# A change to a kernel

A Trainium2 kernel in raw Bass. Each change is traced through the code before it is run; then its result is given, and at the end why.

## The inputs

From the reference program:

~~~python
D_MODEL = 2048
BATCH = 1
SEQ = 256
DEPTH = 1
DEC_BATCH = 8
DEC_SEQ = 8
PAST_LEN = 2048
PAGE_SIZE = 128
NORM_EPS = 1e-6
RWKV_HEAD_DIM = 64
RWKV_WIDTH = D_MODEL // 2
RWKV_HEADS = RWKV_WIDTH // RWKV_HEAD_DIM
W_LORA = 96
A_LORA = 96
G_LORA = 256
RWKV_PROJ = 3 * RWKV_WIDTH + W_LORA + A_LORA + G_LORA
RWKV_GN_EPS = 64e-5
V_DIM = 128
MLA_WIDTH = D_MODEL - RWKV_WIDTH
MLA_HEADS = MLA_WIDTH // V_DIM
Q_LORA = 512
KV_LORA = 256
NOPE_DIM = 128
ROPE_DIM = 64
ROPE_THETA = 10000.0
MLA_SCALE = (NOPE_DIM + ROPE_DIM) ** -0.5
Q_BLOCK = 128
IN_PROJ = RWKV_PROJ + Q_LORA + KV_LORA + ROPE_DIM
MIX_WIDTH = RWKV_WIDTH + MLA_WIDTH
MEM_TOKENS = 256
MEM_HEADS = 4
MEM_HEAD_DIM = 128
MEM_WIDTH = MEM_HEADS * MEM_HEAD_DIM
MEM_SCALE = MEM_HEAD_DIM ** -0.5
N_GROUPS = 4
EXPERTS_PER_GROUP = 8
N_EXPERTS = N_GROUPS * EXPERTS_PER_GROUP
TOP_K = 2
EXPERT_FF = 512
MOE_BLOCK = 128
kernel_name = "hymba_rwkv7_mla_hmoe_step"
F32 = jnp.float32
~~~

The reference program's inputs, by name, type and shape:

~~~text
x_prompt: float32 [1, 256, 2048]
x_sample: float32 [8, 8, 2048]
mem_prompt: float32 [1, 256, 2048]
cache_kv_latent: float32 [1, 160, 128, 256]
cache_k_rope: float32 [1, 160, 128, 64]
cache_mem_k: float32 [1, 8, 256, 4, 128]
cache_mem_v: float32 [1, 8, 256, 4, 128]
state_rwkv: float32 [1, 8, 16, 64, 64]
state_rwkv_shift: float32 [1, 8, 3520]
page_table: int32 [8, 16]
ln_mix_g: float32 [1, 2048]
w_in: float32 [1, 2048, 4352]
rwkv_mu: float32 [1, 3520]
rwkv_w0: float32 [1, 1024]
rwkv_w_w2: float32 [1, 96, 1024]
rwkv_a0: float32 [1, 1024]
rwkv_w_a2: float32 [1, 96, 1024]
rwkv_w_g2: float32 [1, 256, 1024]
rwkv_k_k: float32 [1, 1024]
rwkv_k_a: float32 [1, 1024]
rwkv_r_k: float32 [1, 16, 64]
rwkv_gn_g: float32 [1, 1024]
rwkv_gn_b: float32 [1, 1024]
mla_q_norm_g: float32 [1, 512]
mla_w_qb: float32 [1, 512, 1536]
mla_kv_norm_g: float32 [1, 256]
mla_w_kvb: float32 [1, 256, 2048]
w_out: float32 [1, 2048, 2048]
ln_mem_g: float32 [1, 2048]
mem_norm_g: float32 [1, 2048]
w_mq: float32 [1, 2048, 512]
w_mk: float32 [1, 2048, 512]
w_mv: float32 [1, 2048, 512]
w_mo: float32 [1, 512, 2048]
ln_moe_g: float32 [1, 2048]
w_router_c: float32 [1, 2048, 4]
b_router_c: float32 [1, 4]
w_router_f: float32 [1, 2048, 32]
b_router_f: float32 [1, 32]
w_gate: float32 [1, 32, 2048, 512]
w_up: float32 [1, 32, 2048, 512]
w_down: float32 [1, 32, 512, 2048]
final_norm_g: float32 [2048]
~~~

## The kernel

This version passes the check below. Parts that the changes do not touch are left out, as marked.

~~~python
import math
from contextlib import ExitStack
import concourse.bass as bass
import numpy as np
from concourse import mybir
F32 = mybir.dt.float32
I32 = mybir.dt.int32
ALU = mybir.AluOpType
ACT = mybir.ActivationFunctionType
AX = mybir.AxisListType
D = 2048
DT = D // 128
SEQ, NB, ND = 256, 8, 8
TILE = (128, 128, NB * ND)
T = sum(TILE)
# ... lines 16 to 18 left out
QL, KVL, ROPE = 512, 256, 64
IN_PROJ = RPROJ + QL + KVL + ROPE
MH, NOPE, VD = 8, 128, 128
PAGE, NPG, NPHYS = 128, 16, 160
MLA_SCALE = (NOPE + ROPE) ** -0.5
# ... lines 24 to 39 left out
VECTORS = [("mu", 28), ("w0", 8), ("a0", 8), ("k_k", 8), ("k_a", 8), ("r_k", 8), ("gn_g", 8), ("gn_b", 8), ("ln_mix", 16),
           ("q_norm", 4), ("kv_norm", 2), ("ln_mem", 16), ("ln_moe", 16), ("mem_norm", 16)]
VECTOR_AT = {}
# ... lines 43 to 49 stand in the diff
    TABLE_AT[_name] = (sum(n for _, n in TABLES[:len(TABLE_AT)]), _n)
TABLE_W = sum(n for _, n in TABLES)
def tables():
# ... lines 53 to 55 left out
    def put(name, value):
        at, n = TABLE_AT[name]
        out[:value.shape[0], at:at + value.shape[1]] = value
    put("ident", p == q)
# ... lines 60 to 65 stand in the diff
            rot[b + 32 + i, b + i] = -1
            rot[b + i, b + 32 + i] = 1
    put("rot", rot)
    t = np.arange(T)[None, :]
    put("carry", np.where(t < SEQ, t % CH != 0, (t - SEQ) % ND != 0) * np.ones((128, 1)))
    near = p % 64 // CH == q // CH
    put("after64", (near & (p % 64 > q))[:, :64])
    put("lower64", (near & (p // SUB % 2 == 1) & (q // SUB % 2 == 0))[:, :64])
    put("upto64", (near & (p % 64 <= q))[:, :64])
    same = p % 32 // ND == q // ND
    put("after8", (same & (p % 32 > q))[:, :32])
    put("upto8", (same & (p % 32 <= q))[:, :32])
    put("quarter", (p % 64 // SUB == q)[:, :4])
    put("own4", (p % 32 // ND == q)[:, :4])
    put("eye2", (p % 64 == q)[:, :64])
    put("causal", np.where(q <= p, 0.0, NEG))
    inv = np.float32(10000.0) ** (-np.arange(32, dtype=np.float32) / np.float32(32))
    pos = np.concatenate([np.arange(SEQ), np.tile(NPG * PAGE + np.arange(ND), NB)]).astype(np.float32)
    ang = inv[:, None] * pos[None, :]
    put("cos", np.tile(np.cos(ang), (4, 1)))
    put("sin", np.tile(np.sin(ang), (4, 1)))
# ... lines 87 to 93 left out
class Shared:
    def __init__(self):
        self.finished = []
    def semaphore(self, nc, name):
        self.finished.append(nc.alloc_semaphore(name))
        return self.finished[-1]
# ... lines 100 to 104 left out
            def _(pool):
                pool.nop()
# ... lines 107 to 109 left out
    def table(self, name):
        at, n = TABLE_AT[name]
        return self.tables_sb[:, at:at + n]
def load_front(nc, d, S):
    with ExitStack() as ctx:
        sb = lambda n, s, t=F32: ctx.enter_context(nc.sbuf_tensor(n, s, t))
        ps = lambda n, s=(128, 512): ctx.enter_context(nc.psum_tensor(n, list(s), F32))
        sem = lambda n: S.semaphore(nc, n)
# ... lines 118 to 130 left out
        with nc.Block() as block:
            @block.sync
            def _(sp):
                sp.dma_start(S.tables_sb[:, 0:128], d['tables'][:, 0:128]).then_inc(ident_in, 16)
                xp = d['x_prompt'][0].rearrange("(i p) n -> i p n", p=128)
                for i, n in enumerate(TILE):
                    sp.dma_start(x[0:n, i, :], xp[i] if i < 2 else d['x_sample'].rearrange("b t n -> (b t) n")).then_inc(x_in[i], 16)
                for s in range(len(S.raw)):
                    load_in_weights(sp, d, S, s)
                sp.dma_start(S.tables_sb[:, 128:], d['tables'][:, 128:]).then_inc(tables_in, 16)
                sp.wait_ge(tables_in, 16)
            @block.gpsimd
            def _(pool):
                pool.memset(rows[:, :, :], 0.0).then_inc(cleared, 1)
                pool.memset(S.eps[:, :], EPS).then_inc(cleared, 1)
# ... lines 146 to 184 left out
            def _(act):
# ... lines 186 to 195 left out
                def square(i):
# ... lines 197 to 202 left out
                    act.activation(root[0:n, i:i + 1], ss[0:n, i:i + 1], ACT.Sqrt, bias=S.eps[0:n, :], scale=1.0 / D).then_inc(rooted, 1)
# ... lines 204 to 223 left out
            def _(dve):
# ... lines 225 to 231 left out
                def gain(i):
                    n = TILE[i]
                    for q in range(4):
                        dve.wait_ge(turned, 4 * i + q + 1)
                        dve.tensor_tensor(hT[:, 4 * q:4 * q + 4, at[i]:at[i] + n], p_s[(4 * i + q) % 3][:, 0:4 * n].rearrange("p (t n) -> p t n", t=4),
                                          S.vec("ln_mix")[:, 4 * q:4 * q + 4].unsqueeze(2).to_broadcast([128, 4, n]), ALU.mult).then_inc(gained, 1)
# ... lines 238 to 262 left out
def load_in_weights(eng, d, S, s):
    w = d['w_in'][0].rearrange("(t p) n -> p t n", p=128)
    _, c, m = IN_TILES[s]
    eng.dma_start(S.raw[s % RAWS][:, :, 0:m], w[:, :, c:c + m]).then_inc(S.raw_in[s % RAWS], 16)
def project_in(nc, d, S, outs):
    total = len(IN_TILES)
    MIXED = [s for s, (t, _, _) in enumerate(IN_TILES) if t < 28]
    with ExitStack() as ctx:
        sem = lambda n: S.semaphore(nc, "in_" + n)
        sb = lambda n, s, t=F32: ctx.enter_context(nc.sbuf_tensor(n, s, t))
# ... lines 273 to 295 left out
        dst = [S.r[:, t, :] for t in range(8)] + [S.k[:, t, :] for t in range(8)] + [S.v[:, t, :] for t in range(8)] + [xw[:, 1, :], xa[:, :], xw[:, 2, :], xw[:, 3, :]] \
# ... lines 297 to 302 left out
        with nc.Block() as block:
            @block.sync
            def _(sp):
                sp.dma_start(w_w2[:, :], d['rwkv_w_w2'][0]).then_inc(lora_in, 16)
                sp.dma_start(w_a2[:, :], d['rwkv_w_a2'][0]).then_inc(lora_in, 16)
                sp.dma_start(S.xT_dram, S.xT[:, :, :].rearrange("p t n -> p (t n)")).then_inc(parked, 16)
                for s in range(RAWS, total):
                    sp.wait_ge(low, s - RAWS + 1)
                    load_in_weights(sp, d, S, s)
            @block.gpsimd
            def _(pool):
                pool.wait_ge(z_used, 16)
                for e in range(2):
                    pool.memset(E_p[e][:, :, 0], 1.0).then_inc(ones_set, 1)
                    pool.memset(E_s[e][:, :, 0], 1.0).then_inc(ones_set, 1)
            @block.tensor
            def _(pe):
# ... lines 320 to 340 left out
                def sums(j):
# ... lines 342 to 349 left out
                    pe.matmul(p_z[1][:, 0:T], S.table("headsum"), nrm, start=True, stop=True).then_inc(summed, 1)
# ... lines 351 to 387 left out
            def _(act):
# ... lines 389 to 421 left out
                for s, (t, c, m) in enumerate(IN_TILES):
# ... lines 423 to 431 left out
                    elif t % 2 == 0:
                        if t > 28:
                            act.wait_ge(other, t - 28)
                        act.copy(dst[t], bank[0:m, 0:T]).then_inc(other, 1)
# ... lines 436 to 455 left out
            def _(dve):
# ... lines 457 to 467 left out
                def front(j):
# ... lines 469 to 473 left out
                    dve.tensor_tensor_scan(cum[e], S.table("carry"), S.lw[:, j, :], 0.0, ALU.mult, ALU.add).then_inc(cum_made, 1)
# ... lines 475 to 506 left out
                for s, (t, c, m) in enumerate(IN_TILES):
# ... lines 508 to 518 left out
                    elif t % 2:
                        dve.wait_ge(done, s + 1)
                        dve.wait_ge(other, t - 28)
                        dve.tensor_copy(dst[t], bank[0:m, 0:T]).then_inc(other, 1)
# ... lines 523 to 570 left out
def rwkv_heads(nc, d, S, outs, sb):
    with ExitStack() as ctx:
        sem = lambda n: S.semaphore(nc, n)
        ident = S.ident
# ... lines 575 to 577 left out
        S.arena = sb("rw_arena", [128, sum(w for _, w in names)])
        S.at_X, S.at_solve = at["X"], at["solve"]
# ... lines 580 to 606 left out
        S.nn = flat("X", 0, 4096).rearrange("p (c j n) -> p c j n", c=NCH, j=HP)
        assert at["epos"] == at["cum"] + FULL and HP * 336 >= 2560 and at["tmp"] == at["bb"] + FULL and FULL + 1536 == 4096
        S.y = y = S.al
# ... lines 610 to 642 left out
        with nc.Block() as block:
# ... lines 644 to 669 left out
            def _(pool):
# ... lines 671 to 685 left out
                        pool.tensor_tensor(x, x, S.table("upto64").rearrange("p (z t) -> p z t", z=2).unsqueeze(1).to_broadcast([128, 8, 2, CH]), ALU.mult).then_inc(Rk_masked, 1)
# ... lines 687 to 697 left out
                for u in range(2):
                    js = slice(4 * u, 4 * u + 4)
                    pool.tensor_tensor(mts[:, js, :, 0:64], eye.to_broadcast([128, 4, NB, 64]), eall[:, js, 1, :].unsqueeze(3).to_broadcast([128, 4, NB, 64]), ALU.mult).then_inc(mts_eye, 1)
# ... lines 701 to 709 left out
            def _(pe):
# ... lines 711 to 934 left out
                def centre(p):
# ... lines 936 to 940 left out
                    pe.matmul(B(("cen", p))[:, :], S.table("centre"), piece(y, p), start=True, stop=True).then_inc(filled, 1)
# ... lines 942 to 983 left out
            def _(act):
# ... lines 985 to 998 left out
                def expand(x_exp, f):
                    for b in range(4):
                        act.activation(x_exp[:, :, b, 0:64], WS[f][:, :, 0:64], ACT.Copy, scale=S.table("own4")[:, b:b + 1]).then_inc(exp_made, 1)
# ... lines 1002 to 1080 left out
            def _(dve):
# ... lines 1082 to 1086 left out
                dve.tensor_tensor(AkS.rearrange("p j (b s) -> p j s b", b=4), inS[:, 1], S.table("after8").rearrange("p (b s) -> p s b", b=4).unsqueeze(1).to_broadcast([128, HP, 8, 4]), ALU.mult)
# ... lines 1088 to 1104 left out
                        done(dve.tensor_tensor(Ak[:, 8 * n[2]:8 * n[2] + 8, n[1], :].rearrange("p m (z s) -> p m z s", z=2), src.rearrange("p (m f s) -> p f m s", f=2, s=CH)[:, 1].unsqueeze(2).to_broadcast([128, 8, 2, CH]), halves("after64"), ALU.mult))
# ... lines 1106 to 1115 left out
                for t in range(1, SUB):
                    n, w = (6, 8) if t < 8 else (2, SUB)
                    part = prod[:, 0:n * w * w].rearrange("p (b c s) -> p b c s", b=n, c=w)[:, :, 0:t, 0:t]
                    solve(t, Tm[:, 0:n, 0:t, t], Dl[:, 0:n, t, 0:t].unsqueeze(2).to_broadcast([128, n, t, t]), Tm[:, 0:n, 0:t, 0:t], part).then_inc(solved, 1)
# ... lines 1120 to 1135 left out
                dve.tensor_tensor(TNS.rearrange("p j (b t) -> p j b t", b=4), Ts[:, :, 0:HP].rearrange("p c j -> p j c").unsqueeze(2).to_broadcast([128, HP, 4, 8]),
                                  S.table("own4").unsqueeze(1).unsqueeze(3).to_broadcast([128, HP, 4, 8]), ALU.mult).then_inc(tns_made, 1)
# ... lines 1138 to 1233 left out
def mla_project(nc, d, S, outs):
    with ExitStack() as ctx:
        sb = lambda n, s, t=F32: ctx.enter_context(nc.sbuf_tensor(n, s, t))
        ps = lambda n, s=(128, 512): ctx.enter_context(nc.psum_tensor(n, list(s), F32))
        sem = lambda n: S.semaphore(nc, n)
        w_qb = S.w_qb
        w_ukT = sb("w_ukT", [128, MH, KVL]); w_rope = sb("w_rope", [128, MH // 2, 4, 2 * ROPE]); paired = sem("rope_weights_paired")
# ... lines 1241 to 1245 left out
        qb_in = [sem("qb_in_first"), sem("qb_in_rest")]; kvb_in = sem("kvb_in")
        produced = sem("q_produced"); copied = [sem("q_copied_v"), sem("q_copied_a")]; gained = sem("q_gained"); squared = sem("feature_squared"); sums_made = sem("feature_sums_made"); summed = sem("feature_summed"); rooted = sem("feature_rooted")
        inverted = sem("feature_inverted"); turned_by = sem("rope_scaled"); key_steps = sem("key_steps"); latents = sem("latents_made")
# ... lines 1249 to 1254 stand in the diff
            outputs += [("nope", 2 * j), ("nope", 2 * j + 1), ("raw", j)] + ([("uk", g) for g in range(4)] if j == UK_AT else [])
        outputs += [("lat", x) for x in range(2 * MH)]
# ... lines 1257 to 1259 left out
        with nc.Block() as block:
            @block.sync
            def _(sp):
                wide = NOPE + ROPE
                w = d['mla_w_qb'][0].rearrange("(t p) n -> p t n", p=128)
# ... lines 1265 to 1270 stand in the diff
                        dst = outs[2 + o][0, 0, 128 * i:128 * i + 128, :] if i < 2 else outs[8 + o][0].rearrange("b t n -> (b t) n")
                        sp.dma_start(dst, src[0:n, i, :]).then_inc(latents_out, 16)
                sp.wait_ge(latents_out, 96)
            @block.gpsimd
            def _(pool):
# ... lines 1276 to 1281 stand in the diff
                    if k >= 4:
                        pe.wait_ge(copied[by[k - 4]], nth[k - 4])
                def rotate(j):
# ... lines 1285 to 1287 left out
                    pe.matmul(p_rot[(j + 1) % 2][:, 0:T], S.table("rot"), q_raw[:, j, :], start=True, stop=True).then_inc(rotated, 1)
                pe.matmul(p_rot[0][0:64, 0:T], S.table("rot")[0:64, 0:64], S.kr[:, :], start=True, stop=True).then_inc(rotated, 1)
                for x in range(2):
                    pe.wait_ge(sums_made, x + 1)
                    pe.matmul(p_tok[x][:, 0:T], S.table("ones"), sums[:, x, :], start=True, stop=True).then_inc(summed, 1)
                pe.wait_ge(gained, 4)
                pe.wait_ge(qb_in[0], 16)
                for j in range(MH // 2):
# ... lines 1296 to 1320 left out
                    if j == TOK_AT:
# ... lines 1322 to 1324 left out
                        for i, n in enumerate(TILE):
# ... lines 1326 to 1329 left out
                            pe.transpose(p_tok[i % 2][0:n, 256:320], S.kp[:, 128 * i:128 * i + n], S.ident[0:64, 0:64]).then_inc(tok_turned, 1)
# ... lines 1331 to 1339 left out
            def copy_ukT(eng, copy, parity):
                for g in range(4):
                    k = at["uk", g]
                    if by[k] == parity:
                        eng.wait_ge(produced, k + 1)
                        copy(w_ukT[:, 2 * g:2 * g + 2, :].rearrange("p h n -> p (h n)"), bank[k % 4][:, :]).then_inc(copied[parity], 1)
            @block.vector
            def _(dve):
# ... lines 1348 to 1360 left out
                def rope(j):
# ... lines 1362 to 1408 left out
            def _(act):
                for t in range(4):
                    act.activation(S.qn[:, t, :], S.qa[:, t, :], ACT.Copy, scale=gains_q[:, t:t + 1]).then_inc(gained, 1)
                for x, width in enumerate((QL, KVL)):
                    act.wait_ge(summed, x + 1)
                    act.activation(root[:, x, :], p_tok[x][:, 0:T], ACT.Sqrt, bias=S.eps[:, :], scale=1.0 / width).then_inc(rooted, 1)
                for j in range(MH // 2):
                    k = at["raw", j]
                    act.wait_ge(produced, k + 1)
                    act.copy(q_raw[:, j, :], bank[k % 4][:, 0:T]).then_inc(copied[1], 1)
                    if j == UK_AT:
                        copy_ukT(act, act.copy, 1)
                    if j == TOK_AT:
                        for i, n in enumerate(TILE):
                            act.wait_ge(tok_turned, i + 1)
                            act.copy(S.c_tok[0:n, i, :], p_tok[i % 2][0:n, 0:256]).then_inc(tok_copied, 1)
                            act.copy(S.kp_tok[0:n, i, :], p_tok[i % 2][0:n, 256:320]).then_inc(tok_copied, 1)
                for h in range(MH):
                    k = at["lat", 2 * h + 1]
                    act.wait_ge(produced, k + 1)
                    act.copy(S.q_lat[:, 1, h, :], bank[k % 4][:, 0:T]).then_inc(copied[1], 1)
def mla_prompt(nc, d, S):
    with ExitStack() as ctx:
        sb = lambda n, s, t=F32: ctx.enter_context(nc.sbuf_tensor(n, s, t))
        ps = lambda n, s=(128, 1024): ctx.enter_context(nc.psum_tensor(n, list(s), F32))
        sem = lambda n: S.semaphore(nc, n)
        score = sb("score_p", [128, 2, 4, SEQ]); prob = sb("prob_p", [128, 2, 4, SEQ]); probT = sb("probT_p", [128, 4, 2, 128])
        stat = sb("stat_p", [128, 4, 4, 4])
        p_s = [ps("pp_s0"), ps("pp_s1")]; p_t = ps("pp_t"); p_o = ps("pp_o")
        scored = sem("p_scored"); masked = sem("p_masked"); chain = sem("p_chain"); bias = sem("p_bias"); exped = sem("p_exped"); norm = sem("p_norm")
# ... lines 1439 to 1455 stand in the diff
                    i, q = GROUPS[g]
                    w = 128 * (i + 1)
                    if g >= 2:
# ... lines 1459 to 1467 left out
                for g, (i, q) in enumerate(GROUPS):
# ... lines 1469 to 1474 left out
                    for x in range(4):
                        for b in range(i + 1):
                            ins = pe.transpose(p_t[:, 256 * x + 128 * b:256 * x + 128 * b + 128], prob[:, g % 2, x, 128 * b:128 * b + 128], S.ident)
# ... lines 1478 to 1486 left out
                    ins.then_inc(made, 1)
            @block.vector
            def _(dve):
# ... lines 1490 to 1494 left out
                def largest(g):
# ... lines 1496 to 1500 left out
                    dve.tensor_tensor(score[:, g % 2, :, w - 128:w], src[:, :, w - 128:w], S.table("causal").unsqueeze(1).to_broadcast([128, 4, 128]), ALU.add).then_inc(masked, 1)
# ... lines 1502 to 1504 left out
                def normalize(g):
# ... lines 1506 to 1508 left out
                    dve.tensor_tensor(prob[:, g % 2, :, 0:w], prob[:, g % 2, :, 0:w], stat[:, 3, g, :].unsqueeze(2).to_broadcast([128, 4, w]), ALU.mult).then_inc(norm, 1)
                def keep_turned(g):
                    i = GROUPS[g][0]
                    dve.wait_ge(turned, g + 1)
                    if g >= 1:
                        dve.wait_ge(made, g)
                    dve.tensor_copy(probT[:, 0:2, 0:i + 1, :], p_t[:, 0:512].rearrange("p (x b n) -> p x b n", x=2, b=2)[:, :, 0:i + 1, :]).then_inc(tv, 1)
                def keep_out(g):
                    i, q = GROUPS[g]
                    dve.wait_ge(made, g + 1)
# ... lines 1519 to 1529 left out
            def _(act):
                def exponentials(g):
                    w = 128 * (GROUPS[g][0] + 1)
                    act.wait_ge(bias, g + 1)
                    if g >= 2:
                        act.wait_ge(turned, g - 1)
                    for x in range(4):
                        act.activation(prob[:, g % 2, x, 0:w], score[:, g % 2, x, 0:w], ACT.Exp, bias=stat[:, 1, g, x:x + 1], scale=MLA_SCALE,
                                       accum_out=stat[:, 2, g, x:x + 1]).then_inc(exped, 1)
                exponentials(0)
                for g, (i, q) in enumerate(GROUPS):
                    act.wait_ge(turned, g + 1)
                    if g >= 1:
                        act.wait_ge(made, g)
# ... lines 1544 to 1571 stand in the diff
        new = sb("new_scores", [64, 64]); p_new = sb("p_new", [64, 64]); p_newT = sb("p_newT", [64, 64])
        stat = sb("stat_s", [128, 12]); o_rows = sb("o_rows", [128, KVL]); o_sum = sb("o_half", [128, 2, 64])
        p_s = ps("ps_s", (128, 1024)); p_t = [ps("ps_t0"), ps("ps_t1")]; p_n = ps("ps_n"); p_pt = ps("ps_pt", (128, 1024)); p_o = ps("ps_o")
        turned = sem("k_turned"); kept = [sem("k_copied_v"), sem("k_copied_a")]; q_ready = sem("sq_ready"); scored = sem("s_scored"); chain = sem("s_chain"); bias = sem("s_bias")
        exped = sem("s_exped"); p_turned = sem("s_p_turned"); p_v = sem("s_pt_v"); p_a = sem("s_pt_a"); made = sem("s_made"); rows = sem("s_rows"); o_turned = sem("s_o_turned"); stored = sem("s_kept")
# ... lines 1577 to 1583 left out
        def samples(eng, first, body):
            first()
            with eng.Fori(0, NB // NBUF) as it:
                for par in range(NBUF):
                    body(NBUF * it + par, par, it)
            for b in range(NB // NBUF * NBUF, NB):
                body(b, b % NBUF, b // NBUF)
# ... lines 1591 to 1615 stand in the diff
                        else:
                            e, n = keeper(k - 4)
                            pe.wait_ge(kept[e], len(KEEPS[e]) * b + n)
                        if k < 8:
                            for ci in range(2):
                                for x in range(2):
                                    ins = pe.transpose(ring[k % 4][:, 256 * ci + 128 * x:256 * ci + 128 * x + 128], lat[par][:, 2 * k + x, 128 * ci:128 * ci + 128], S.ident)
                        else:
                            pe.nop(nofuse=True)
                            for x in range(4):
                                ins = pe.transpose(ring[k % 4][0:64, 128 * x:128 * x + 128], rope[par][:, 4 * (k - 8) + x, :], S.ident)
# ... lines 1627 to 1635 left out
                def new_keys(b):
                    pe.wait_ge(stored, b)
                    pe.nop(nofuse=True)
# ... lines 1639 to 1641 left out
                def body(b, par, it):
# ... lines 1643 to 1656 left out
                    pe.transpose(p_n[0:64, 64:128], p_new[:, :], S.ident[0:64, 0:64]).then_inc(p_turned, 1)
# ... lines 1658 to 1664 left out
                    pe.matmul(p_o[0:64, 0:KVL], p_newT[:, :], S.c_tok[0:64, 2, :], start=False, stop=True).then_inc(made, 1)
# ... lines 1666 to 1689 left out
                for _ in range(NBUF):
                    pe.nop().then_inc(made, 1)
                samples(pe, first, body)
            def keep(eng, copy, who, b, some):
                for k in KEEPS[who][some]:
                    eng.wait_ge(turned, NI * b + k + 1)
# ... lines 1696 to 1701 left out
            def _(dve):
# ... lines 1703 to 1706 left out
                def body(b, par, it):
# ... lines 1708 to 1735 left out
                    dve.wait_ge(made, NBUF + b + 1)
                    dve.tensor_scalar(o_rows[:, :], p_o[:, 0:KVL], stat[:, 9:10], None, ALU.mult).then_inc(rows, 1)
# ... lines 1738 to 1752 left out
            def _(act):
                def queries(b):
                    act.copy(qs[:, :, :, :].rearrange("p c h t -> p (c h) t"), S.q_lat[:, :, :, bass.ds(SEQ + ND * b, ND)].rearrange("p c h t -> p (c h) t"))
                    act.copy(qps[:, :, :], S.q_pe[:, :, bass.ds(SEQ + ND * b, ND)]).then_inc(q_ready, 1)
                def first():
                    queries(0)
                    keep(act, act.copy, 1, 0, slice(0, None))
                def body(b, par, it):
                    if not isinstance(b, int) or b + 1 < NB:
                        keep(act, act.copy, 1, b + 1, slice(0, 2))
                    act.wait_ge(bias, b + 1)
                    act.activation(prob[:, :], p_s[:, :], ACT.Exp, bias=stat[:, 4:5], scale=MLA_SCALE, accum_out=stat[:, 5:6])
                    act.activation(p_new[:, :], new[:, :], ACT.Exp, bias=stat[0:64, 4:5], scale=MLA_SCALE, accum_out=stat[0:64, 6:7]).then_inc(exped, 1)
                    if not isinstance(b, int) or b + 1 < NB:
                        queries(b + 1)
                        keep(act, act.copy, 1, b + 1, slice(2, None))
                    act.wait_ge(p_turned, b + 1)
                    act.copy(p_newT[:, :], p_n[0:64, 64:128])
                    act.copy(probT[:, 4:8, :].rearrange("p j n -> p (j n)"), p_pt[:, 512:1024]).then_inc(p_a, 1)
                samples(act, first, body)
# ... lines 1773 to 1778 left out
def heads_out(nc, d, S):
    w = d['w_out'][0].rearrange("(t p) n -> p t n", p=128)
    with ExitStack() as ctx:
        sem = lambda n: S.semaphore(nc, "ho_" + n)
        sb = lambda n, s, t=F32: ctx.enter_context(nc.sbuf_tensor("ho_" + n, s, t))
# ... lines 1784 to 1792 left out
            def _(sp):
                def load(k):
                    sp.dma_start(raw[k % 4], w[:, :, 128 * k:128 * k + 128]).then_inc(S.raw_out_in[k % 4], 16)
                for k in range(1, 4):
                    load(k)
                sp.wait_ge(uv_made, MH)
                sp.dma_start(S.xT[:, :, :].rearrange("p t n -> p (t n)"), S.xT_dram).then_inc(xT_in, 16)
                sp.wait_ge(w_low, 1)
                load(4)
                sp.dma_start(S.mem_tokens, d['mem_prompt'][0].rearrange("(i p) n -> p i n", p=128)).then_inc(S.mem_in, 16)
                sp.dma_start(weight_view(S.spare_late[0], 0), memory_weights(d, 0)).then_inc(S.mem_w_in[0], 16)
                for k in range(5, DT):
                    sp.wait_ge(w_low, k - 3)
                    load(k)
                sp.wait_ge(w_low, 13)
                sp.dma_start(weight_view(S.spare_late[1], 1), memory_weights(d, 1)).then_inc(S.mem_w_in[1], 16)
# ... lines 1809 to 1834 left out
            def _(act):
                def split(k):
                    act.wait_ge(S.raw_out_in[k % 4], 16 * (k // 4 + 1))
                    if k >= 2:
                        act.wait_ge(done, k - 1)
                    act.copy(wh[k % 2][:, :, :], raw[k % 4]).then_inc(w_high, 1)
                for t in range(8):
                    act.copy(xh[:, t, :], S.mix[:, t, :]).then_inc(x_high, 1)
                split(0)
                for h in range(MH):
                    act.wait_ge(uv_made, h + 1)
                    act.copy(xh[:, 8 + h, :], p_uv[h % 4][:, 0:T]).then_inc(x_high, 1)
                for k in range(1, DT):
                    split(k)
            @block.vector
            def _(dve):
                def split(k):
                    dve.wait_ge(w_high, k + 1)
                    if k >= 2:
                        dve.wait_ge(done, k - 1)
                    dve.tensor_tensor(wl[k % 2][:, :, :], raw[k % 4], wh[k % 2][:, :, :], ALU.subtract).then_inc(w_low, 1)
                for t in range(8):
                    dve.wait_ge(x_high, t + 1)
                    dve.tensor_tensor(xl[:, t, :], S.mix[:, t, :], xh[:, t, :], ALU.subtract).then_inc(x_low, 1)
                for h in range(MH):
                    dve.wait_ge(x_high, 8 + h + 1)
                    dve.tensor_tensor(xl[:, 8 + h, :], p_uv[h % 4][:, 0:T], xh[:, 8 + h, :], ALU.subtract).then_inc(x_low, 1)
                split(0)
                dve.wait_ge(xT_in, 16)
                for k in range(DT):
                    if k + 1 < DT:
                        split(k + 1)
                    dve.wait_ge(done, k + 1)
                    dve.tensor_tensor(S.xT[:, k, :], S.xT[:, k, :], acc[k % 4][:, 0:T], ALU.add).then_inc(added, 1)
def memory_in(nc, d, S, outs):
    PARTS = 12
    with ExitStack() as ctx:
        sb = lambda n, s, t=F32: ctx.enter_context(nc.sbuf_tensor(n, s, t))
        sem = lambda n: S.semaphore(nc, "mi_" + n)
        spare = S.mix[:, :, :].rearrange("p t n -> p (t n)")
# ... lines 1875 to 1887 left out
        with nc.Block() as block:
            @block.sync
            def _(sp):
                for c in range(2, PARTS):
                    if c >= 4:
                        sp.wait_ge(w_low, c - 3)
                    sp.dma_start(weight_view(raw[c % 4], c), memory_weights(d, c)).then_inc(S.mem_w_in[c % 4], 16)
                for x, buf in ((0, mem_k), (1, S.mem_v)):
                    for i in range(2):
                        sp.wait_ge(kv_kept, 2 * x + i + 1)
                        sp.dma_start(outs[4 + x][0, 0, 128 * i:128 * i + 128].rearrange("p h n -> p (h n)"), buf[:, i, :]).then_inc(out, 16)
                sp.dma_start(S.w_router[:, :, 0:NG], d['w_router_c'][0].rearrange("(t p) n -> p t n", p=128)).then_inc(S.router_in, 16)
                sp.dma_start(S.w_router[:, :, NG:], d['w_router_f'][0].rearrange("(t p) n -> p t n", p=128)).then_inc(S.router_in, 16)
                sp.dma_start(S.router_bias[:, 0:NG], d['b_router_c'].to_broadcast([128, NG])).then_inc(S.router_in, 16)
                sp.dma_start(S.router_bias[:, NG:], d['b_router_f'].to_broadcast([128, NE])).then_inc(S.router_in, 16)
                sp.wait_ge(out, 64)
            @block.tensor
            def _(pe):
# ... lines 1906 to 1936 left out
                pe.matmul(p_sum[:, 0:T], S.table("ones"), total[:, 0:T], start=True, stop=True).then_inc(x_summed, 1)
# ... lines 1938 to 1956 left out
            def _(act):
# ... lines 1958 to 1966 left out
                def token_squares():
                    for i in range(2):
                        for h in range(2):
                            if i or h:
                                act.wait_ge(mem_squared, 2 * i + h)
                            act.activation(squares[:, 0:D // 2], S.mem_tokens[:, i, D // 2 * h:D // 2 * h + D // 2], ACT.Square, accum_out=mem_ss[:, i, h:h + 1]).then_inc(mem_squared, 1)
                def token_root():
                    act.wait_ge(mem_summed, 1)
                    act.activation(mem_root[:, :], mem_sum[:, :], ACT.Sqrt, bias=S.eps[:, :], scale=1.0 / D).then_inc(mem_rooted, 1)
# ... lines 1976 to 1992 left out
                for c in range(2, PARTS):
# ... lines 1994 to 1999 left out
                    if c == 9:
                        act.wait_ge(x_summed, 1)
                        act.activation(x_root, p_sum[:, 0:T], ACT.Sqrt, bias=S.eps[:, :], scale=1.0 / D).then_inc(x_rooted, 1)
# ... lines 2003 to 2063 left out
def memory_attend(nc, d, S):
    with ExitStack() as ctx:
        sb = lambda n, s, t=F32: ctx.enter_context(nc.sbuf_tensor(n, s, t))
        ps = lambda n, s=(128, 1024): ctx.enter_context(nc.psum_tensor(n, list(s), F32))
        sem = lambda n: S.semaphore(nc, n)
# ... lines 2069 to 2075 left out
        S.wmo_in = [sem(f"wmo_in{i}") for i in range(4)]
        k_in = [sem(f"msk_in{b}") for b in range(NB)]; v_in = sem("msv_in"); q_ready = sem("ms_q")
        scored = sem("mp_scored"); chain = sem("mp_chain"); bias = sem("mp_bias"); exped = sem("mp_exped"); norm = sem("mp_norm"); turned = sem("mp_turned"); kept = sem("mp_kept"); made = sem("mp_made"); out = sem("mp_out")
# ... lines 2079 to 2081 left out
        with nc.Block() as block:
            @block.sync
            def _(sp):
                for b in range(NB):
                    sp.dma_start(k[:, b, :, :], d['cache_mem_k'][0, b].rearrange("(i p) h n -> p i (h n)", p=128)).then_inc(k_in[b], 16)
                for b in range(NB):
                    sp.dma_start(v[:, b, :, :], d['cache_mem_v'][0, b].rearrange("(i p) h n -> p i (h n)", p=128)).then_inc(v_in, 16)
                for x in range(2):
                    sp.dma_start(out_weights(S)[:, :, 512 * x:512 * x + 512], d['w_mo'][0, :, 512 * x:512 * x + 512].rearrange("(t p) n -> p t n", p=128)).then_inc(S.wmo_in[x], 16)
            @block.gpsimd
            def _(pool):
                pool.memset(q[:, :, :, :], 0.0).then_inc(q_ready, 1)
                pool.wait_ge(q_ready, 1)
                pool.tensor_copy(q[:, :, :, 0:ND].rearrange("p b h t -> p h b t"), S.mem_q[:, :, SEQ:T].rearrange("p h (b t) -> p h b t", b=NB)).then_inc(q_ready, 1)
            @block.tensor
            def _(pe):
# ... lines 2098 to 2108 left out
                def prompt_out(i):
# ... lines 2110 to 2113 left out
                    ins.then_inc(made, 1)
# ... lines 2115 to 2159 left out
            def copy_keys(eng, copy, b):
                eng.wait_ge(k_turned, b + 1)
                copy(kT[:, b, :, :].rearrange("p h n -> p (h n)"), p_b[b % 2][:, :]).then_inc(k_copied[b % 2], 1)
            @block.vector
            def _(dve):
# ... lines 2165 to 2169 left out
                def normalize(i):
                    dve.wait_ge(exped, MEMH * (i + 1))
                    step(dve.reciprocal(stat[:, 3, i, :], stat[:, 2, i, :]))
                    dve.tensor_tensor(prob[:, i, :, :], prob[:, i, :, :], stat[:, 3, i, :].unsqueeze(2).to_broadcast([128, MEMH, MEM]), ALU.mult).then_inc(norm, 1)
# ... lines 2174 to 2203 left out
            def _(act):
                def keep_turned(i):
                    act.wait_ge(turned, i + 1)
                    if i:
                        act.wait_ge(made, i)
                    act.copy(probT[:, :, :, :].rearrange("p h b n -> p (h b n)"), p_b[0][:, :]).then_inc(kept, 1)
                for i in range(2):
                    act.wait_ge(bias, i + 1)
                    for h in range(MEMH):
                        act.activation(prob[:, i, h, :], p_a[i][:, 256 * h:256 * h + 256], ACT.Exp, bias=stat[:, 1, i, h:h + 1], scale=MEM_SCALE, accum_out=stat[:, 2, i, h:h + 1]).then_inc(exped, 1)
                for b in range(1, NB, 2):
                    copy_keys(act, act.copy, b)
                keep_turned(0)
                act.wait_ge(shifted, 1)
                act.activation(prob_s[:, 0:4, :], prob_s[:, 0:4, :], ACT.Exp, scale=MEM_SCALE).then_inc(s_exped, 1)
                keep_turned(1)
                act.wait_ge(shifted, 2)
                act.activation(prob_s[:, 4:8, :], prob_s[:, 4:8, :], ACT.Exp, scale=MEM_SCALE).then_inc(s_exped, 1)
                act.wait_ge(s_turned, 1)
                act.copy(probT_s[:, 0:4, :, :].rearrange("p b i n -> p (b i n)"), p_b[0][:, :]).then_inc(s_kept[1], 1)
# ... lines 2224 to 2233 left out
    before = sum(n for _, _, n in S.still_parts[g][:k])
# ... lines 2235 to 2241 left out
def memory_out_and_route(nc, d, S):
    T = S.T
    with ExitStack() as ctx:
        sb = lambda n, s, t=F32: ctx.enter_context(nc.sbuf_tensor(n, s, t))
        ps = lambda n, s=(128, 512): ctx.enter_context(nc.psum_tensor(n, list(s), F32))
        sem = lambda n: S.semaphore(nc, n)
        w_out = [out_weights(S), sb("w_mo", [128, MEMH, D // 2])]
        w_router, bias, xT, ident = S.w_router, S.router_bias, S.xT, S.ident
        x2 = [S.w[4][:, 0:D], S.w[4][:, D:2 * D], S.w[5][:, 0:D]]; gains = S.w[5][:, D:2 * D]
        w_gained = sb("w_router_gained", [128, DT, NG + NE]); logitsT = sb("logits_T", [NG + NE, T])
        squares = S.tables_sb[:, TABLE_AT["centre"][0] + MEMH * T:TABLE_AT["centre"][0] + MEMH * T + 3 * 512].rearrange("p (i n) -> p i n", i=3); ss = sb("x2_ss", [128, 3, 4]); ssum = sb("x2_ssum", [128, 3]); root = sb("x2_root", [128, 3]); inv = sb("x2_inv", [128, 3]); early_root = sb("early_root", [128, 1])
# ... lines 2253 to 2263 left out
        before = S.tables_sb[:, TABLE_W - 128:TABLE_W]
        ones = S.table("ones")
# ... lines 2266 to 2280 left out
        with nc.Block() as block:
# ... lines 2282 to 2346 left out
            def _(pe):
                for m in range(DT + 2):
                    if m < DT:
# ... lines 2350 to 2355 left out
                        ins.then_inc(made, 1)
# ... lines 2357 to 2393 left out
            def _(act):
# ... lines 2395 to 2416 left out
                act.activation(root[:, :], ssum[:, :], ACT.Sqrt, bias=S.eps[:, :], scale=1.0 / D).then_inc(rooted, 1)
# ... lines 2418 to 2428 left out
            def _(dve):
# ... lines 2430 to 2437 left out
                dve.tensor_tensor(w_gained[:, :, :], w_router[:, :, :], S.vec("ln_moe").unsqueeze(2).to_broadcast([128, DT, NG + NE]), ALU.mult).then_inc(gained, 1)
                uses = {6: 0, 7: 1, 8: 2, 10: 3, 11: 4, 12: 5, 14: 6, 15: 7}
                for m in range(DT):
                    dve.wait_ge(made, m + 1)
# ... lines 2442 to 2503 left out
def experts(nc, d, S, outs, ident):
    with ExitStack() as ctx:
        sb = lambda n, s, t=F32: ctx.enter_context(nc.sbuf_tensor(n, s, t))
        ps = lambda n, s=(128, 512): ctx.enter_context(nc.psum_tensor(n, list(s), F32))
        sem = lambda n: S.semaphore(nc, n)
# ... lines 2509 to 2536 left out
        with nc.Block() as block:
            @block.sync
            def _(sp):
# ... lines 2540 to 2576 left out
                sp.dma_start(S.final_g, d['final_norm_g'].unsqueeze(0).to_broadcast([128, D])).then_inc(S.final_g_in, 16)
                for i, n in enumerate(TILE):
                    sp.wait_ge(ready, i + 1)
                    dst = outs[0][0, 128 * i:128 * i + 128, :] if i < 2 else outs[1].rearrange("b t n -> (b t) n")
                    sp.dma_start(dst, out[i][0:n, :]).then_inc(stored, 16)
# ... lines 2582 to 2775 left out
            def _(act):
# ... lines 2777 to 2809 left out
                for i, n in enumerate(TILE):
# ... lines 2811 to 2815 left out
                    act.activation(ss[0:n, i, 1:2], ss[0:n, i, 0:1], ACT.Sqrt, bias=S.eps[0:n, :], scale=1.0 / D).then_inc(root, 1)
            @block.gpsimd
            def _(pool):
                last_row = pool.to_reg(2 * T - 1)
                pool.nop().then_inc(y_free, 1)
                def scatter(n):
# ... lines 2822 to 2825 left out
                    pool.indirect_dma_start(out=halves, out_offset=bass.IndirectOffsetOnAxis(ap=row[:, 0:1], axis=0),
                                            in_=y[:, :], in_offset=None, bounds_check=last_row, oob_is_err=False, compute_op=ALU.add).then_inc(y_out, 16)
                    pool.wait_ge(y_out, 16 * n)
                    pool.nop().then_inc(y_free, 1)
# ... lines 2830 to 2839 left out
                pool.nop().then_inc(y_kept, 1)
def build(nc, d, outs):
    with ExitStack() as ctx:
        sb = lambda n, s, t=F32: ctx.enter_context(nc.sbuf_tensor(n, s, t))
        sem = lambda n: ctx.enter_context(nc.semaphore(n))
        S = Shared()
        S.T = T
        S.x2_dram = nc.dram_tensor("x2_dram", [T, D], F32).ap()
        S.xT_dram = nc.dram_tensor("xT_dram", [128, DT * T], F32).ap()
        S.tables_sb = sb("tables_sb", [128, TABLE_W]); S.vectors = sb("vectors", [128, 256]); S.eps = sb("eps", [128, 1])
        S.ident = S.table("ident")
        S.slot_of = sb("slot_of", [128, 2 * SL]); S.no_row = sb("no_row", [128, 1]); S.row_base = sb("row_base", [128, 1]); S.row_of = sb("row_of", [128, 3, NE, 4])
        S.pos_of = sb("pos_of", [128, 3, NE + 1]); S.most = sb("most", [128, 1], I32); S.shift = sb("shift", [128, 1])
        S.shifted = sem("shifted"); S.w_in = [sem(f"w_in_e{g}") for g in range(6)]
# ... lines 2854 to 2861 left out
        S.qa, S.kv, S.kr, S.k, S.sg, S.st_out = part(128, 4, T), part(128, 2, T), part(64, T), part(128, 8, T), part(128, 2, T), part(128, 512)
        at[0] = 0
        S.mem_kT, S.mem_v, S.mem_q = part(128, MEMH, MEM), part(128, 2, 512), part(128, MEMH, T)
        S.mem_o = S.tables_sb[:, TABLE_AT["centre"][0]:TABLE_AT["centre"][0] + MEMH * T].rearrange("p (h n) -> p h n", h=MEMH)
        S.o_lat = low[:, 0:2 * MH * T].rearrange("p (c h n) -> p c h n", c=2, h=MH)
        S.probT_s = low[:, 2 * MH * T:2 * MH * T + 1024].rearrange("p (j n) -> p j n", j=8)
        S.h3 = low[:, :].rearrange("p (i t q) -> p i t q", i=3, t=DT)
        with ExitStack() as c1:
# ... lines 2870 to 2872 left out
            with ExitStack() as c2:
                sb2 = lambda n, s, t=F32: c2.enter_context(nc.sbuf_tensor(n, s, t))
                vak = sb2("rw_vak", [128, 3 * HP, T]); S.v, S.a, S.kp = vak[:, 0:8, :], vak[:, 8:16, :], vak[:, 16:24, :]; S.xT = vak[:, 0:DT, :]; S.rate_key = vak[:, 8:24, :].rearrange("p (f j) t -> p f j t", f=2)
                S.al = sb2("rw_al", [128, HP, T]); S.eall = sb2("e_all", [128, HP, 2, NCH])
                with ExitStack() as c3:
                    sb3 = lambda n, s, t=F32: c3.enter_context(nc.sbuf_tensor(n, s, t))
                    S.xh, S.xl = sb3("x_high", [128, DT, T], FR), sb3("x_low", [128, DT, T], FR); S.raw = [sb3(f"w_in_raw{i}", [128, DT, 128]) for i in range(RAWS)]
                    S.prev = sb3("mix_prev", [128, 28, NB]); S.raw_in = [S.semaphore(nc, f"raw_in{i}") for i in range(RAWS)]
# ... lines 2881 to 2887 left out
            late = S.xT[:, :, :].rearrange("p t n -> p (t n)")
            KVB = 2 * MH * (NOPE + VD)
            assert KVB + 3 * T <= DT * T
# ... lines 2891 to 2897 stand in the diff
                    mla_project(nc, d, S, outs)
                page_buffers(nc, S, sb2)
                mla_prompt(nc, d, S)
                at = TABLE_AT["centre"][0]
                assert at + D <= TABLE_AT["cos"][0]
                late_table = S.tables_sb[:, at:at + D]
# ... lines 2904 to 2906 left out
            S.mem_tokens = low[:, 0:2 * D].rearrange("p (i n) -> p i n", i=2); S.mem_in = sem("mem_in"); S.mem_w_in = [sem(f"mem_w_in{i}") for i in range(4)]
            S.spare_late = [low[:, 2 * D:3 * D], late_table]
# ... lines 2909 to 2916 left out
            table_row = S.tables_sb[:, TABLE_AT["headsum"][0]:TABLE_W]
# ... lines 2918 to 2920 left out
            S.final_x = [S.w[i][:, D:2 * D] for i in range(3)]; S.final_g = S.w[3][:, D:2 * D]
            S.final_g_in = S.semaphore(nc, "final_g_in"); S.final_in = [S.semaphore(nc, f"final_in{i}") for i in range(3)]
# ... lines 2923 to 2925 left out
def kernel(**inputs):
# ... lines 2927 to 2934 left out
    outs = [nc.dram_tensor(f"out_{i}_dram", shape, F32, kind="ExternalOutput").ap() for i, shape in enumerate(OUTPUTS)]
# ... lines 2936 to 2938 left out
~~~

## The check

Each version is built for the chip and then run in the instruction-level simulator with its race detector on. The run must end, and the outputs must be finite and agree with the reference within bounds. A version can fail by a data race, a semaphore race, a deadlock, NaN or inf, wrong values, a read of memory that it has not written, or a refusal by the build. The simulator fills memory that was never written with NaN and refuses most reads of bytes that still belong to an earlier tile.

## Change 1, to the kernel above

~~~diff
--- before.py
+++ after.py
@@ -43,7 +43,7 @@
 for _name, _n in VECTORS:
     _at = sum(n for _, n in VECTORS[:len(VECTOR_AT)])
     VECTOR_AT[_name] = (_at if _at < 106 else _at - 106 + 128, _n)
-TABLES = [("ident", 128), ("headsum", 128), ("ones", 128), ("rot", 128), ("centre", 128), ("spare", D - T - 200 - 64 - 64 - 128 - 128), ("carry", T), ("after64", 64), ("upto64", 64), ("lower64", 64), ("after8", 32), ("upto8", 32),
+TABLES = [("ident", 128), ("headsum", 128), ("ones", 128), ("rot", 128), ("centre", 128), ("sub_row", 1), ("spare", D - T - 200 - 64 - 64 - 128 - 128 - 1), ("carry", T), ("after64", 64), ("upto64", 64), ("lower64", 64), ("after8", 32), ("upto8", 32),
           ("quarter", 4), ("own4", 4), ("eye2", 64), ("causal", 128), ("cos", T), ("sin", T), ("own_causal", NB * 64)]
 TABLE_AT = {}
 for _name, _n in TABLES:
@@ -60,6 +60,7 @@
     put("headsum", p // 64 == q // 64)
     put("ones", np.ones((128, 128)))
     put("centre", (p == q) - (p // 64 == q // 64) / 64)
+    put("sub_row", p % 8)
     rot = np.zeros((128, 128))
     for b in (0, 64):
         for i in range(32):
@@ -1249,6 +1250,7 @@
         rotated = sem("rotated"); rot_used = sem("rot_used"); cos_part = sem("rope_cos_part"); tok_turned = sem("tok_turned"); tok_copied = sem("tok_copied"); latents_out = sem("latents_out")
         cos, sin = S.table("cos"), S.table("sin")
         gains_q, gains_kv = S.vec("q_norm"), S.vec("kv_norm")
+        numbers = sb("page_numbers", [128, NB], I32); numbers_f = sb("page_numbers_f", [128, NB]); numbers_in = sem("page_numbers_in"); row_steps = sem("page_row_steps")
         UK_AT, TOK_AT = 1, 2
         outputs = []
         for j in range(MH // 2):
@@ -1265,6 +1267,7 @@
                 sp.dma_start(w_qb[:, :, 0:2 * wide], w[:, :, 0:2 * wide]).then_inc(qb_in[0], 16)
                 sp.dma_start(w_qb[:, :, 2 * wide:], w[:, :, 2 * wide:]).then_inc(qb_in[1], 16)
                 sp.dma_start(S.w_kvb, d['mla_w_kvb'][0].rearrange("(t p) n -> p t n", p=128)).then_inc(kvb_in, 16)
+                sp.dma_start(numbers[:, :].rearrange("(p r) b -> p r b", r=8), d['page_table'].rearrange("b p -> p b").unsqueeze(1).to_broadcast([NPG, 8, NB]), allow_slow_non_contiguous=True).then_inc(numbers_in, 16)
                 for i, n in enumerate(TILE):
                     sp.wait_ge(tok_copied, 2 * (i + 1))
                     for o, src in ((0, S.c_tok), (1, S.kp_tok)):
@@ -1276,6 +1279,13 @@
                 for j in range(MH // 2):
                     pool.wait_ge(qb_in[min(j, 1)], 16)
                     pool.tensor_copy(w_rope[:, j, :, :].rearrange("p t (h c) -> p t h c", h=2), w_qb[:, :, :].rearrange("p t (h c) -> p t h c", c=NOPE + ROPE)[:, :, 2 * j:2 * j + 2, NOPE:]).then_inc(paired, 1)
+                pool.wait_ge(numbers_in, 16)
+                pool.tensor_copy(numbers_f[:, :], numbers[:, :]).then_inc(row_steps, 1)
+                pool.wait_ge(row_steps, 1)
+                pool.tensor_scalar(numbers_f[:, :], numbers_f[:, :], 8.0, S.table("sub_row"), ALU.mult, ALU.add).then_inc(row_steps, 1)
+                pool.wait_ge(row_steps, 2)
+                pool.tensor_copy(S.page_rows[:, :], numbers_f[:, :]).then_inc(row_steps, 1)
+                pool.wait_ge(row_steps, 3)
             @block.tensor
             def _(pe):
                 def free(k):
@@ -1439,17 +1449,10 @@
         turned = sem("p_turned"); tv = sem("p_turn_v"); ta = sem("p_turn_a"); made = sem("p_made"); ov = sem("p_out_v")
         GROUPS = [(i, q) for i in range(2) for q in range(2)]
         with nc.Block() as block:
-            @block.sync
-            def _(sp):
-                sp.dma_start(S.pages[:, :], d['page_table'].rearrange("b n -> (b n)").unsqueeze(0)).then_inc(S.table_in, 16)
-                sp.wait_ge(S.table_in, 16)
-                for b in range(NBUF - 1):
-                    pages_by_sp(d, S, sp, b)
             @block.gpsimd
             def _(pool):
-                pool.wait_ge(S.table_in, 16)
-                for b in range(NBUF - 1):
-                    pages_by_pool(d, S, pool, b)
+                for b in range(NBUF):
+                    gather_pages(pool, d, S, b)
             @block.tensor
             def _(pe):
                 def scores(g):
@@ -1544,28 +1547,21 @@
                     act.copy(probT[:, 2:4, 0:i + 1, :], p_t[:, 512:1024].rearrange("p (x b n) -> p x b n", x=2, b=2)[:, :, 0:i + 1, :]).then_inc(ta, 1)
                     if g < 3:
                         exponentials(g + 1)
-NBUF, SP_ROPE = 3, 3
+NBUF = 3
 def page_buffers(nc, S, sb):
-    S.pages = sb("page_numbers", [1, NB * NPG], I32)
     S.lat = [sb(f"lat{i}", [128, NPG, KVL]) for i in range(NBUF)]; S.rope = [sb(f"rope{i}", [128, NPG, ROPE]) for i in range(NBUF)]
-    S.table_in = S.semaphore(nc, "page_table_in"); S.sp_in = [S.semaphore(nc, f"pages_in_sp{i}") for i in range(NBUF)]; S.pool_in = [S.semaphore(nc, f"pages_in_pool{i}") for i in range(NBUF)]
-def load_pages(eng, S, b, loads, signal):
-    for p in range(NPG):
-        if any(p in which for _, _, which in loads):
-            page = eng.value_load(S.pages[0:1, NPG * b + p:NPG * b + p + 1], min_val=0, max_val=NPHYS - 1)
-        for cache, dst, which in loads:
-            if p in which:
-                eng.dma_start(dst[b % NBUF][:, p, :], cache[bass.ds(page, 1), :, :].rearrange("i p n -> p (i n)")).then_inc(signal[b % NBUF], 16)
-def pages_by_sp(d, S, sp, b):
-    load_pages(sp, S, b, [(d['cache_kv_latent'][0], S.lat, range(NPG)), (d['cache_k_rope'][0], S.rope, range(SP_ROPE))], S.sp_in)
-def pages_by_pool(d, S, pool, b):
-    load_pages(pool, S, b, [(d['cache_k_rope'][0], S.rope, range(SP_ROPE, NPG))], S.pool_in)
+    S.lat_in = [S.semaphore(nc, f"lat_in{i}") for i in range(NBUF)]; S.rope_in = [S.semaphore(nc, f"rope_in{i}") for i in range(NBUF)]
+def gather_pages(pool, d, S, b):
+    last_row = NPHYS * 8 - 1
+    for cache, dst, signal in ((d['cache_kv_latent'][0], S.lat, S.lat_in), (d['cache_k_rope'][0], S.rope, S.rope_in)):
+        pool.indirect_dma_start(out=dst[b % NBUF][:, :, :].rearrange("p k n -> p (k n)"), out_offset=None, in_=cache.rearrange("i (r k) n -> (i r) (k n)", r=8),
+                                in_offset=bass.IndirectOffsetOnAxis(ap=S.page_rows[:, b:b + 1], axis=0), bounds_check=last_row, oob_is_err=False).then_inc(signal[b % NBUF], 16)
 def mla_sample(nc, d, S):
     with ExitStack() as ctx:
         sb = lambda n, s, t=F32: ctx.enter_context(nc.sbuf_tensor(n, s, t))
         ps = lambda n, s=(128, 512): ctx.enter_context(nc.psum_tensor(n, list(s), F32))
         sem = lambda n: S.semaphore(nc, n)
-        lat, rope, sp_in, pool_in = S.lat, S.rope, S.sp_in, S.pool_in
+        lat, rope, lat_in, rope_in = S.lat, S.rope, S.lat_in, S.rope_in
         kT = sb("kT", [128, 2, NPG * PAGE]); kpT = sb("kpT", [64, NPG * PAGE])
         qs = sb("q_of_sample", [128, 2, MH, ND]); qps = sb("qp_of_sample", [64, MH, ND])
         prob = sb("prob_s", [128, 1024]); probT = S.probT_s
@@ -1591,25 +1587,20 @@
         with nc.Block() as block:
             @block.sync
             def _(sp):
-                pages_by_sp(d, S, sp, NBUF - 1)
-                for b in range(NBUF, NB):
-                    sp.wait_ge(made, b + 1)
-                    sp.nop(nofuse=True)
-                    pages_by_sp(d, S, sp, b)
+                sp.wait_ge(made, NBUF + 1)
                 sp.dma_start(S.raw_out, d['w_out'][0].rearrange("(t p) n -> p t n", p=128)[:, :, 0:128]).then_inc(S.raw_out_in[0], 16)
             @block.gpsimd
             def _(pool):
-                pages_by_pool(d, S, pool, NBUF - 1)
                 for b in range(NBUF, NB):
                     pool.wait_ge(made, b + 1)
-                    pool.nop(nofuse=True)
-                    pages_by_pool(d, S, pool, b)
+                    gather_pages(pool, d, S, b)
             @block.tensor
             def _(pe):
                 def turn(b, par, it):
-                    pe.wait_ge(sp_in[par], 16 * (NPG + SP_ROPE) * (it + 1))
-                    pe.wait_ge(pool_in[par], 16 * (NPG - SP_ROPE) * (it + 1))
+                    pe.wait_ge(lat_in[par], 16 * (it + 1))
                     for k in range(NI):
+                        if k == 8:
+                            pe.wait_ge(rope_in[par], 16 * (it + 1))
                         if k < 4:
                             for e in range(2):
                                 pe.wait_ge(kept[e], len(KEEPS[e]) * b)
@@ -2891,7 +2882,7 @@
             with ExitStack() as c2:
                 sb2 = lambda n, s, t=F32: c2.enter_context(nc.sbuf_tensor(n, s, t))
                 S.w_kvb = late[:, 0:KVB].rearrange("p (c n) -> p c n", c=2); S.c = late[:, KVB:KVB + 2 * T].rearrange("p (c n) -> p c n", c=2); S.kp = late[0:64, KVB + 2 * T:KVB + 3 * T]
-                S.c_tok = sb2("c_tok", [128, 3, KVL]); S.kp_tok = sb2("kp_tok", [128, 3, ROPE])
+                S.page_rows = sb2("page_rows", [128, NB], I32); S.c_tok = sb2("c_tok", [128, 3, KVL]); S.kp_tok = sb2("kp_tok", [128, 3, ROPE])
                 S.q_lat = sb2("q_lat", [128, 2, MH, T]); S.q_pe = sb2("q_pe", [64, MH, T])
                 with ExitStack() as c3:
                     S.qn = c3.enter_context(nc.sbuf_tensor("qn", [128, 4, T], F32)); S.w_qb = c3.enter_context(nc.sbuf_tensor("w_qb", [128, 4, MH * (NOPE + ROPE)], F32))
~~~

### Trace

1. The diff in order.
 - Tables: adds `sub_row`, 1 column, and shrinks `spare` by 1. `put("sub_row", p % 8)` fills it.
 - `mla_project`: adds `numbers` (I32 [128,8]), `numbers_f`, `numbers_in` and `row_steps`. It adds one sync DMA and three Pool operations that fill `S.page_rows`.
 - `mla_prompt`: drops the sync block. Pool gathers b = 0, 1, 2.
 - `page_buffers`: drops `S.pages` and the old semaphores, and adds `lat_in[3]` and `rope_in[3]`. `gather_pages` issues two indirect DMAs.
 - `mla_sample`: sync keeps only the `raw_out` load, now after `made >= 4`. Pool gathers b = 3..7. PE waits on `lat_in` first and on `rope_in` at k = 8.
 - `build`: adds `S.page_rows`, I32 [128,8].

2. Table columns. T = 320, so the old spare is 2048-320-200-64-64-128-128 = 1144, and the new one is 1143. From `centre` to `cos`: 128+1+1143+320+192+64+8+64+128 = 2048 = D. The assertion `at + D <= TABLE_AT["cos"][0]` holds with equality, and `carry` and everything after it keep their offsets. If `p` is [128,1], `put` fills one column. If it is wider, the overflow falls in spare and is harmless. The load of `tables[:, 128:]` is waited for in `load_front`. Whether an omitted line uses spare as scratch before `mla_project` cannot be told.

3. Could the changed key order give wrong values? The cache view `(i r) (k n)` with r = 8 has k = 16, so a latent row is 16*256 = 4096 elements and a rope row is 16*64 = 1024. The destinations are [128,4096] and [128,1024]. Partition 8p+r should get row 8*page+r, so `lat[q, k]` is token 16q+k. Transposes take chunk 2k+x of `lat` and chunk 4(k-8)+x of `rope`, so both use the same permutation of tokens across chunks. All past keys are visible, and softmax with its weighted sum does not depend on order. The probability-times-latent lines are partly left out, but the printed chunk structure stays consistent. Largest index: 159*8+7 = 1279 = `last_row`, in bounds.

4. Buffer reuse. `made` starts with three nop increments. For b = 3 Pool waits for 4, which sample 0 supplies. For b = 5 it waits for 6, from sample 2. For b = 7 it waits for 8, from sample 4, which used slot 7%3 = 1. `made` sits on the final matmul, and the Trainium skill's TensorE page says matmuls complete in program order, so the slot's earlier transposes are finished. The rope gather follows the waiting latent gather on the same issuing queue. Removing the nop leaves no unguarded write.

5. DMA counts. Each gather adds 16 to its own slot semaphore. Slot 0 serves b = 0, 3, 6 with waits of 16, 32, 48. Slot 1 serves 1, 4, 7. Slot 2 serves 2, 5 with 16 and 32. The next gather on a slot starts only after PE consumed the previous one, having waited on both semaphores. No two in-flight gathers share a semaphore. At k = 8, `rope_in` is waited for before the first `rope[par]` transpose, and the existing `pe.nop(nofuse=True)` sits between. No cycle appears: PE needs gather b, and gather b needs only sample b-3.

6. Does the earlier `raw_out` load hit live data? It now follows `made >= 4` instead of the last page load. The definition of `S.raw_out` is left out. The printed `mla_sample` lines read no table between `centre` and `cos`, and `sub_row` was consumed two blocks before. No fault can be shown.

7. Pool arithmetic. Copy I32 to F32, then multiply by 8.0 and add a [128,1] operand, then copy to I32. All are SBUF operands, and integers up to 1279 are exact in FP32. `row_steps` is waited for at 1, 2 and 3, covering each producer. `page_rows` lives in the outer `c2`, so it survives into both gathering blocks. Added space is 32 + 64 bytes; the removed page list was 512 bytes, in a different scope.

8. Who writes the `numbers` bytes? The first reader is `pool.tensor_copy(numbers_f[:, :], numbers[:, :])` over 128 partitions. The only writer is the DMA into `numbers[:, :].rearrange("(p r) b -> p r b", r=8)`. The source shape is [16,8,8] and the destination shape [16,8,8], and the source repeats legally through `to_broadcast`. The strided source elements carry an explicit permission argument.

9. Is the destination pattern addressed as intended? Its dims are p: 16 steps of 8 partitions; r: 8 steps of one partition; b: 8 elements. The second dim is a non-leading dim that steps whole partitions of SBUF. The Trainium skill's DMA page warns of this form: it builds and runs, the DGE takes the partition from dim 0 only, and later steps go along that partition's row. It exempts only a destination walked through a shape register, which this is not.

10. By hand under that rule, for p = 0: r = 0 lands in partition 0, bytes 0..31 of `numbers`. r = 1 lands again in partition 0, 32 bytes later, beyond the tensor. r = 7 lands 224 bytes later. For p = 1 everything falls in partition 8, and for p = 15 in partition 120. Partitions 1..7, 9..15 and so on up to 127 of `numbers` are never written, and the overrun reaches `numbers_f` or later allocations.

11. Does the wait close this? `pool.wait_ge(numbers_in, 16)` guarantees landing, not the place. The Pool copy then reads 112 unwritten partitions. No other line fills them. A flat reading of the pattern would instead fill all 128 correctly, and then steps 3 to 7 show nothing else wrong.

12. Weighing. The semaphore protocol, reuse and key permutation close. The one exposed place is the partition-splitting DMA destination, met before any gather. With the addressing the skill describes, the first failure is the Pool copy of `numbers` reading unwritten bytes; garbage row numbers come only later. The doubt is whether the simulator follows flat indexing, which would let the version pass. The forecast is an unwritten read.

Verdict before the run: it reads memory that it has not written, or goes out of bounds (chance of passing: 46 in 100).

### Result

The version was refused by the build.

~~~text
AssertionError: Cannot rearrange SBTensorHandle or PSumTensorHandle across different partitions
  line 2927, in kernel: build(nc, d, outs)
  line 2889, in build: mla_project(nc, d, S, outs)
  line 1263, in mla_project: @block.sync
  line 1270, in _: sp.dma_start(numbers[:, :].rearrange("(p r) b -> p r b", r=8), d['page_table'].rearrange("b p -> p b").unsqueeze(1).to_broadcast([NPG, 8, NB]), allow_slow_non_contiguous=True).then_inc(numbers_in, 16)
~~~

## Trying a fix

Step 9 found the place: in line 1270 `numbers[:, :].rearrange("(p r) b -> p r b", r=8)` steps partitions in a later dim. The build's AssertionError refuses it before any addressing happens. A repair needs plain partition slices: one load per page, eight partitions each.

~~~diff
--- before.py
+++ after.py
@@ -1268,5 +1268,6 @@
                 sp.dma_start(w_qb[:, :, 2 * wide:], w[:, :, 2 * wide:]).then_inc(qb_in[1], 16)
                 sp.dma_start(S.w_kvb, d['mla_w_kvb'][0].rearrange("(t p) n -> p t n", p=128)).then_inc(kvb_in, 16)
-                sp.dma_start(numbers[:, :].rearrange("(p r) b -> p r b", r=8), d['page_table'].rearrange("b p -> p b").unsqueeze(1).to_broadcast([NPG, 8, NB]), allow_slow_non_contiguous=True).then_inc(numbers_in, 16)
+                for g in range(NPG):
+                    sp.dma_start(numbers[8 * g:8 * g + 8, :], d['page_table'][:, g:g + 1].rearrange("b o -> o b").to_broadcast([8, NB]), allow_slow_non_contiguous=True).then_inc(numbers_in, 16)
                 for i, n in enumerate(TILE):
                     sp.wait_ge(tok_copied, 2 * (i + 1))
@@ -1280,5 +1281,5 @@
                     pool.wait_ge(qb_in[min(j, 1)], 16)
                     pool.tensor_copy(w_rope[:, j, :, :].rearrange("p t (h c) -> p t h c", h=2), w_qb[:, :, :].rearrange("p t (h c) -> p t h c", c=NOPE + ROPE)[:, :, 2 * j:2 * j + 2, NOPE:]).then_inc(paired, 1)
-                pool.wait_ge(numbers_in, 16)
+                pool.wait_ge(numbers_in, 16 * NPG)
                 pool.tensor_copy(numbers_f[:, :], numbers[:, :]).then_inc(row_steps, 1)
                 pool.wait_ge(row_steps, 1)
~~~

Sixteen destinations of eight partitions cover all 128, with page g of every sample in partitions 8g to 8g+7. The wait for 256 counts all sixteen loads. Nothing is added in SBUF. The remaining risk lies in what the refusal hid: the keyword `allow_slow_non_contiguous`, the transposed broadcast source, the form of the indirect gathers, and the earlier `raw_out` load. The protocol checked in steps 4 and 5 is unchanged, so a pass is likelier than not. Chance of passing: 77 in 100.

The patched version passed the check.

The run confirms that the slices remove the refusal and that the sixteen loads with the wait for 256 pass together; neither hunk was run alone, and the patched version was not run on a chip. The patch cures the fault for the check and keeps the gathers. It gives up only the single load. "one load per page, eight partitions each" is one choice, not a need: other plain slices that cover the 128 partitions would also do. The check asks for no other mending.

## Why change 1 failed

The rule that decides comes from the message: a view of an `SBTensorHandle` or `PSumTensorHandle` may not be rearranged across its partitions. The Trainium skill's DMA page gives the hardware ground, since partitions come from dim 0 only, but it says that such a view "Builds and runs", which this builder does not allow. Before the change the page table went flat into the single partition of `S.pages`, and no SBUF partition axis was split.

On a chip. The build refuses this version, so no program exists and nothing reaches a chip.

The trace in hindsight. Step 9 found the right operand and then went wrong. It took "it builds and runs" from the DMA page as the builder's behaviour, and so ruled out a refusal. Steps 10 to 12 followed the data into unwritten partitions, a stage that no run reached, and forecast an unwritten read. Step 12 also left open a pass by flat indexing. The builder's own check on `rearrange` was never asked about.

The printed code gave a hint, though no proof. The printed SBUF and PSUM rearranges keep `p` alone as the leading axis, as in `"p (t n) -> p t n"`. Splits of a row axis such as `"(t p) n -> p t n"` stand on DRAM operands like `d['w_in'][0]`. The new line was the exception among them.

Step 8 checked that the shapes [16,8,8] agree and called the source legal, but did not test the destination view for legality at build. Step 7 is wrong in one detail, which decides nothing. It puts the removed page list in a different scope, but `page_buffers(nc, S, sb2)` placed it in `c2`, where `page_rows` now lies; only `numbers` and `numbers_f` are in another scope. The table widths, slot waits and row bound of steps 2 to 5 recount correctly. The patched version passed, so the refusal hid no second fault outside the replaced lines that the check can see.

To carry over. When a DMA's SBUF side gains a `rearrange`, check that the partition axis stays whole and leading. On an `SBTensorHandle` or `PSumTensorHandle`, as in this raw Bass kernel, a split such as `"(p r) b -> p r b"` is refused at build. Doing the blocking with separate DMAs into partition slices also changes the wait count, and the slices have to keep the partition order that any table keyed to the partition assumes, such as `sub_row`.
